# Retention layer and a second attention layer over 1024 tokens

A Trainium2 kernel in Tile, and a series of changes to it. Each change is traced through the code, then its result is given.

`trunk` does not issue instructions directly: a `Recorder` stands in for the engines, turns each call into an `Op`, and finds its `deps` from overlapping views of the same tile. The work runs in phases over halves of 512 tokens, with float32r high and low parts multiplied by `mm3` into PSUM banks of tags such as `ma`, `mb`, `z` and `o`, and with loads and stores on the sync queue. `in_turn_of_buffers` puts the ops into an order in which no tag has more live tiles than its `bufs`. `Plan` then models the five engines, keeps the tensor order fixed, admits an op only when its tile's turn and a slot have come, and chooses the shortest of three schedules. `rec.emit` issues that order under `tc.manual_schedule()`, and the build adds the semaphores and the slot waits.

## The inputs

The reference program's inputs, by name, type and shape:

~~~text
x: float32 [1, 1024, 1024]
ret_norm_pre: float32 [1, 1024]
ret_w_in: float32 [1, 1024, 6144]
ret_w_out: float32 [1, 2048, 1024]
ret_norm_post: float32 [1, 1024]
kv_norm: float32 [1024]
w_kv: float32 [1024, 3072]
sb_norm_pre: float32 [1, 1024]
sb_w_in: float32 [1, 1024, 3072]
sb_w_out: float32 [1, 2048, 1024]
sb_norm_post: float32 [1, 1024]
~~~

## The kernel

This version passes the check below. Parts that the changes do not touch are left out, as marked.

~~~python
import math
from contextlib import ExitStack
import numpy as np
import concourse.bass as bass
import concourse.tile as tile
from concourse import mybir
from concourse._compat import with_exitstack
F32 = mybir.dt.float32
F32R = mybir.dt.float32r
AF = mybir.ActivationFunctionType
ALU = mybir.AluOpType
D = 1024
SEQ = 1024
HT = 512
NH = 4
QK = 256
VD = 512
NPAIR = 4
EPS = 1e-6
GAMMA = [math.exp(math.log1p(-(2.0 ** (-5.0 - h)))) for h in range(NH)]
SKEW = 2
LEAD = 2
QSCALE = 1.0 / math.sqrt(128.0)
G_PRE, G_POST, G_KV, G_SB, G_SBPOST = range(5)
PEE, ACTE, DVEE, POOLE, SPE = range(5)
ENGINES = ("tensor", "scalar", "vector", "gpsimd", "sync")
LAG = {(PEE, ACTE): 37, (PEE, DVEE): 38, (PEE, SPE): 31, (PEE, POOLE): 60,
       (ACTE, PEE): 53, (ACTE, DVEE): 33, (ACTE, POOLE): 68, (ACTE, SPE): 26,
       (DVEE, PEE): 55, (DVEE, ACTE): 34, (DVEE, POOLE): 79, (DVEE, SPE): 28,
       (POOLE, PEE): 55, (POOLE, ACTE): 33, (POOLE, DVEE): 34, (POOLE, SPE): 27,
       (SPE, PEE): 40, (SPE, ACTE): 23, (SPE, DVEE): 24, (SPE, POOLE): 73}
OVERLAP = (0, 100, 80, 45, 0)
DMA_SPARE = 300.0
class Tile:
    def __init__(self, pool, shape, dt, name, tag=None, bufs=None, psum=False, dram=False):
        self.pool, self.shape, self.dt, self.name, self.tag, self.bufs = pool, list(shape), dt, name, tag, bufs
        self.psum, self.dram = psum, dram
        self.real, self.log, self.users, self.left = None, [], 0, 0
        self.at = None
        n = math.prod(self.shape[1:])
        self.grain = 64 if n > 64 else 1
        self.view = View(self, (), np.arange(n, dtype=np.int32).reshape([1] + self.shape[1:]))
    def ap(self):
        if self.real is None:
            kw = dict(tag=self.tag, bufs=self.bufs) if self.bufs else {}
            self.real = self.pool.tile(self.shape, self.dt, name=self.name, **kw)
        return self.real
class View:
    def __init__(self, tile, chain, cells):
        self.tile, self.chain, self.cells = tile, chain, cells
    def _to(self, step, cells):
        return View(self.tile, self.chain + (step,), cells)
    def __getitem__(self, k):
        ks = k if isinstance(k, tuple) else (k,)
        return self._to(("__getitem__", (k,), {}), self.cells[(slice(None),) + ks[1:]])
    def bitcast(self, dt):
        return self._to(("bitcast", (dt,), {}), self.cells)
    def unsqueeze(self, n):
        return self._to(("unsqueeze", (n,), {}), np.expand_dims(self.cells, n))
    def broadcast_to(self, shape):
        return self._to(("broadcast_to", (shape,), {}), self.cells)
    def rearrange(self, how, **kw):
        left, right = how.split("->")
        a, b = _groups(left), _groups(right)
        sizes = dict(kw)
        x = self.cells
        for g, n in zip(a, x.shape):
            known = math.prod(sizes[v] for v in g if v in sizes and v != "p")
            free = [v for v in g if v not in sizes]
            if free:
                sizes[free[0]] = n // known
        names = [v for g in a for v in g]
        x = x.reshape([sizes[v] for v in names])
# ... lines 74 to 76 left out
    def mask(self):
        t = self.tile
        if t.psum:
            return 1
        m = 0
        for c in np.unique(self.cells // t.grain):
            m |= 1 << int(c)
        return m
    def size(self):
        return self.cells.size
    def ap(self):
        x = self.tile.ap()
        for name, a, kw in self.chain:
            x = x[a[0]] if name == "__getitem__" else getattr(x, name)(*a, **kw)
        return x
def _groups(t):
    out, inner = [], None
    for w in t.replace("(", " ( ").replace(")", " ) ").split():
        if w == "(":
            inner = []
        elif w == ")":
            out.append(inner)
            inner = None
        elif inner is not None:
            inner.append(w)
        else:
            out.append([w])
    return out
def _real(x):
    return x.ap() if isinstance(x, View) else x
class Op:
    pass
class Recorder:
    def __init__(self, nc):
        self.nc, self.ops, self.last_weights = nc, [], None
        for e, name in enumerate(ENGINES):
            setattr(self, name, Engine(self, e, name))
    def tile(self, pool, shape, dt, name, **kw):
        return Tile(pool, shape, dt, name, **kw).view
    def add(self, engine, method, args, kw):
        o = Op()
        o.i, o.engine, o.method, o.args, o.kw = len(self.ops), engine, method, args, kw
        views = [x for x in list(args) + list(kw.values()) if isinstance(x, View)]
        out = args[0]
        o.deps, o.tiles = set(), []
        for x in views:
            if x.tile not in o.tiles:
                o.tiles.append(x.tile)
        for x in views:
            t, m, w = x.tile, x.mask(), x is out
            for j, jm, jw in t.log:
                if jm & m and (w or jw):
                    o.deps.add(j)
        for x in views:
# ... lines 131 to 134 left out
        o.deps.discard(o.i)
        self.cost(o, out, [x for x in views if x is not out])
        for t in o.tiles:
            t.users += 1
        self.ops.append(o)
    def cost(self, o, out, ins):
        e, m, kw = o.engine, o.method, o.kw
        n = out.size() if isinstance(out, View) else ins[0].size()
        psum = any(x.tile.psum for x in ins)
        small = sum(1 for x in ins[1:] if x.size() <= 4 < n)
        o.port, o.step = False, 0
        if e == SPE:
            o.bytes, o.store = n * 512, not isinstance(out, View) or out.tile.dram
            o.took = 385
            return
        if e == PEE:
            fp = ins[0].tile.dt == F32 and m == "transpose"
            w = (id(ins[0].tile), ins[0].chain) if m == "matmul" else (id(ins[0].tile), 0)
            key = (ins[0].tile.name, int(ins[0].cells.flat[0]))
            new, self.last_weights = key != self.last_weights, key
            if m == "transpose":
# ... lines 156 to 158 left out
            else:
                pace = n * 0.4434 if n >= 256 else max(n * 0.4434, 112 if new else 57)
            o.step, o.took = pace, pace + 162
            return
# ... lines 163 to 165 left out
        elif e == DVEE:
            if m == "tensor_tensor_scan":
                o.took, o.port = 225 + 2.0 * n, True
            elif m in ("tensor_tensor", "scalar_tensor_tensor"):
                two = sum(1 for x in ins if x.size() > 4) > 1
                o.port = two and not psum
                o.took = (208 if m[0] == "s" and not psum else 147) + 1.046 * n
            elif m == "bn_stats":
                o.took = 692
# ... lines 175 to 184 left out
        o.step = o.took - OVERLAP[e]
    def emit(self, order):
        for o in order:
            f = getattr(getattr(self.nc, ENGINES[o.engine]), o.method)
            f(*[_real(a) for a in o.args], **{k: _real(v) for k, v in o.kw.items()})
class Engine:
    def __init__(self, rec, e, name):
        self._rec, self._e, self._name = rec, e, name
    def __getattr__(self, method):
        return lambda *a, **kw: self._rec.add(self._e, method, a, kw)
def in_turn_of_buffers(ops):
    left, users = {}, {}
    for o in ops:
        for t in o.tiles:
            users[t] = users.get(t, 0) + 1
    live, placed, put, waiting = {}, [None] * len(ops), [], []
    def fits(o):
        if any(placed[j] is None for j in o.deps):
            return False
        return all(t in left or not t.bufs or live.get(t.tag, 0) < t.bufs for t in o.tiles)
    def place(o):
        placed[o.i] = len(put)
        put.append(o)
        for t in o.tiles:
            if t.bufs:
                if t not in left:
                    left[t] = users[t]
                    live[t.tag] = live.get(t.tag, 0) + 1
                left[t] -= 1
                if not left[t]:
                    live[t.tag] -= 1
    for o in ops:
        waiting.append(o)
        k = 0
        while k < len(waiting):
            if fits(waiting[k]):
                place(waiting.pop(k))
                k = 0
            else:
                k += 1
    assert not waiting
    for k, o in enumerate(put):
        o.deps = {placed[j] for j in o.deps}
    for k, o in enumerate(put):
        o.i = k
    return put
class Plan:
    def __init__(self, ops):
        self.ops = ops
        self.succ = [[] for _ in ops]
        for o in ops:
            for j in o.deps:
                self.succ[j].append(o.i)
        users, self.turn = {}, {}
        for o in ops:
            o.gets = [t for t in o.tiles if t.bufs]
            for t in o.tiles:
                if t.bufs:
                    if t not in users:
                        users[t] = []
                        self.turn.setdefault(t.tag, []).append(t)
                    users[t].append(o.i)
        self.users = users
        self.reuse = [[] for _ in ops]
        for seq in self.turn.values():
            for k in range(seq[0].bufs, len(seq)):
                first = users[seq[k]][0]
                ends = sorted((users[t] for t in seq[:k]), key=lambda u: u[-1])
                for j in ends[k - seq[0].bufs]:
                    if j < first:
                        self.reuse[j].append(first)
    def limits(self, when, end):
        late = [0.0] * len(self.ops)
        for o in reversed(self.ops):
            x = when[o.i] if o.engine == PEE else end
            took = 2800 if o.engine == SPE else o.took
            for j in self.succ[o.i]:
                x = min(x, late[j] - took - 40)
            for j in self.reuse[o.i]:
                x = min(x, late[j] - took - 40)
            late[o.i] = x
        return late
    def run(self, late, look=True):
        ops = self.ops
        n = len(ops)
        need = [len(o.deps) for o in ops]
        ready = [0.0] * n
        end = [0.0] * n
        start = [0.0] * n
        waiting = [[] for _ in ENGINES]
        pe = [o.i for o in ops if o.engine == PEE]
        at_pe = 0
        free = [0.0] * 5
        port = {DVEE: 0.0, POOLE: 0.0}
        server = 0.0
        slots = {tag: [0.0] * seq[0].bufs for tag, seq in self.turn.items()}
        next_turn = {tag: 0 for tag in self.turn}
        left = {t: len(u) for t, u in self.users.items()}
        last = dict.fromkeys(self.users, 0.0)
        since = {}
        for o in ops:
            if not need[o.i] and o.engine != PEE:
                waiting[o.engine].append(o.i)
        order = []
        def possible(i):
            o = ops[i]
            r = ready[i]
            for t in o.gets:
                if t in since:
                    r = max(r, since[t])
                    continue
                s = slots[t.tag]
                if not s or self.turn[t.tag][next_turn[t.tag]] is not t:
                    return None
                m = min(s) + 35
                if m > r:
                    r = m
            return r
        def best(e):
            if e == PEE:
                if at_pe == len(pe) or need[pe[at_pe]]:
                    return None
                r = possible(pe[at_pe])
                return None if r is None else (max(r, free[e]), pe[at_pe])
            c = []
            for i in waiting[e]:
                r = possible(i)
                if r is not None:
                    c.append((max(r, free[e]), late[i], i))
            if not c:
                return None
            t0 = min(c)[0]
            t, l, i = min((x for x in c if x[0] <= t0 + 30), key=lambda x: (x[1], x[2]))
            if look:
                step = 385 if e == SPE else ops[i].step
                for x in c:
                    if t < x[0] < t + step and x[1] < l and x[1] < t + step:
                        if l > x[0] + (385 if e == SPE else ops[x[2]].step):
                            t, l, i = x
                            step = 385 if e == SPE else ops[i].step
            return t, i
        while len(order) < n:
            pick = None
            for e in range(5):
                b = best(e)
                if b and (pick is None or b < pick):
                    pick = b
            assert pick, "nothing can go on"
            t, i = pick
            o = ops[i]
            e = o.engine
            if e == SPE:
                server = max(t + 1200, server) + o.bytes / 300.0
                end[i] = server + (217 if o.store else 717) + DMA_SPARE
                free[e] = t + 385
            else:
                took = o.took
                if o.port:
                    other = POOLE if e == DVEE else DVEE
                    if port[other] > t:
                        took += port[other] - t
                    port[e] = t + took - 60
                end[i] = t + took
                free[e] = t + (o.step if e == PEE else took - OVERLAP[e])
            start[i] = t
            order.append(i)
            if e == PEE:
                at_pe += 1
            else:
                waiting[e].remove(i)
            for tl in o.gets:
                if tl not in since:
                    s = slots[tl.tag]
                    since[tl] = min(s) + 35
                    s.remove(min(s))
                    next_turn[tl.tag] += 1
                left[tl] -= 1
                last[tl] = max(last[tl], end[i])
                if not left[tl]:
                    slots[tl.tag].append(last[tl])
            for j in self.succ[i]:
                need[j] -= 1
                f = ops[j].engine
                ready[j] = max(ready[j], end[i] + LAG[e, f] if e != f else free[e] if e == PEE else end[i] + 20)
                if not need[j] and ops[j].engine != PEE:
                    waiting[ops[j].engine].append(j)
        return order, start, end
    def best(self, rounds=3):
        ops = self.ops
        when, t = [0.0] * len(ops), 6000.0
        for o in ops:
            if o.engine == PEE:
                when[o.i] = t
                t += o.step
        found = None
        for _ in range(rounds):
            late = self.limits(when, t + 9000.0)
            order, start, end = self.run(late)
            if found is None or max(end) < found[0]:
                found = (max(end), [ops[i] for i in order], start)
            for o in ops:
                if o.engine == PEE:
                    when[o.i] = start[o.i]
                    t = start[o.i]
        return found
@with_exitstack
def trunk(ctx, tc, xT, wts, gains, trig, ident_in, cols, out):
    nc = rec = Recorder(tc.nc)
    sb = ctx.enter_context(tc.tile_pool(name="sb", bufs=1))
    ps = ctx.enter_context(tc.tile_pool(name="ps", bufs=1, space=bass.MemoryType.PSUM))
    dr = ctx.enter_context(tc.tile_pool(name="dr", bufs=1, space=bass.MemoryType.DRAM))
    BUFS = dict(xh=8, tab=2, wraw=6, whl=3, S=2, qk=1, v=4, vo=4, oT=1, A=5, sgn=2, AT=3,
                ko=2, sg=4, f2=6, acc=2, small=24, col=8, sc0=1, sc1=1, sc2=1, sc3=1, ma=2, mb=2, z=2, o=2)
    cnt = [0]
    def S(tag, shape, dt=F32):
        cnt[0] += 1
        return rec.tile(sb, [128] + list(shape), dt, f"{tag}{cnt[0]}", tag=tag, bufs=BUFS[tag])
    def PS(tag):
        cnt[0] += 1
        return rec.tile(ps, [128, 512], F32, f"p{tag}{cnt[0]}", tag=tag, bufs=BUFS[tag], psum=True)
    def DRAM(name, dt):
        return rec.tile(dr, [128, 1024], dt, name, dram=True)
    def hl(tag):
        return S(tag, [2, 512], F32R)
    def f32(ap):
        return ap.bitcast(F32)
    def dma(dst, src, eng=nc.sync):
        eng.dma_start(dst.bitcast(F32), src.bitcast(F32))
    V, A_, G, MM = nc.vector, nc.scalar, nc.gpsimd, nc.tensor.matmul
    gn = rec.tile(sb, [128, 48], F32, "gn")
    dma(gn[:, 0:40], gains)
    cc = rec.tile(sb, [128, 32], F32, "cc")
    mhalf = rec.tile(sb, [128, 8], F32, "mhalf")
    V.memset(mhalf[:], -0.5)
    warm = rec.tile(sb, [128, 8], F32, "warm")
    A_.activation(warm[:], mhalf[:], AF.Sigmoid)
    ident = rec.tile(sb, [128, 128], F32, "ident")
    identr = rec.tile(sb, [128, 128], F32R, "identr")
    onesr = rec.tile(sb, [128, 128], F32R, "onesr")
    ones = rec.tile(sb, [128, 128], F32, "ones")
    V.memset(ones[:], 1.0)
    banks4 = ("ma", "ma", "mb", "mb")
    def late_constants():
        dma(ident[:], ident_in)
        dma(cc[:], cols)
        V.tensor_copy(identr[:], ident[:])
        V.tensor_copy(onesr[:], ones[:])
    def gcol(which, c):
        return gn[:, which * 8 + c:which * 8 + c + 1]
# ... lines 434 to 442 left out
    def mm3(p, lh, ll, rh, rl, start, stop, goes_on=False):
        kw = dict(skip_group_check=True) if goes_on else {}
        MM(p, lh, rh, start=start, stop=False, **kw)
        MM(p, lh, rl, start=False, stop=False, **kw)
        MM(p, ll, rh, start=False, stop=stop, **kw)
    class Chunks(list):
        def __init__(self, chunks, pre=None):
            super().__init__(chunks)
            self.pre = pre
        def __getitem__(self, i):
            x = super().__getitem__(i)
            return Chunks(x, None if i.start else self.pre) if isinstance(i, slice) else x
        def __add__(self, other):
            turn = self[-2]
            def both():
                other.pre()
                turn()
            return Chunks(list(self)[:-2] + [both, self[-1]] + list(other), self.pre)
    def ahead(n, make):
        box = {}
        def get(u):
            if u < n and u not in box:
                box[u] = make(u)
            return box.get(u)
        return get
    def proj(base, xh, typ, evac, gain=None):
        box = {}
        get = ahead(4, lambda kk: unit(base + kk, gain(kk) if gain else None))
        def chunk(j):
# ... lines 472 to 478 left out
            for b in (2 * half, 2 * half + 1):
# ... lines 480 to 483 left out
                else:
                    n = slice(512 * c, 512 * c + 512)
                    mm3(banks[b][:], x[:, 0, bl], x[:, 1, bl], w[:, 0, n], w[:, 1, n], i == 0, i == 7)
            if j >= 12 and c:
                evac(2 * half, banks)
        return Chunks([lambda j=j: chunk(j) for j in range(16)], lambda: get(0))
    def outproj(base, oT, y_d, first, acc=None, tags=None):
        box = {}
        get = ahead(4, lambda ng: unit(base + ng))
        def sum_so_far(c):
            y = S("f2", [512])
            if not first:
                dma(y[:], y_d[c])
            return y
        sums = ahead(8, sum_so_far)
        def chunk(j):
# ... lines 500 to 504 left out
            if half == 0:
                box["p"] = PS(tags[c % 4] if tags and c < 4 else banks4[c % 4])
                sums(c)
                if not first:
                    sums(c + 1)
                    sums(c + 2)
# ... lines 511 to 520 left out
            dma(y_d[c], y[:])
            if acc is not None:
                sumsq(acc, y[:], c)
        return Chunks([lambda j=j: chunk(j) for j in range(16)], lambda: get(0))
    def merge(main, *sides, nxt=None):
        done = [0] * len(sides)
        for i, m in enumerate(main):
            if nxt and nxt.pre and i == len(main) - 2:
                nxt.pre()
            m()
            for k, (steps, lead, tail) in enumerate(sides):
                n = len(main) - lead - tail
                upto = min(len(steps), len(steps) * max(0, i + 1 - lead) // n)
                while done[k] < upto:
                    steps[done[k]]()
                    done[k] += 1
# ... lines 537 to 553 left out
    def diag(col):
        d = hl("sgn")
        for b in range(4):
            n = slice(128 * b, 128 * b + 128)
            V.tensor_scalar(d[:, 0, n], ident[:], col[:, b:b + 1], None, ALU.mult)
            V.scalar_tensor_tensor(d[:, 1, n], ident[:], col[:, b:b + 1], f32(d[:, 0, n]), ALU.mult, ALU.subtract)
        return d
    def keep_row(d):
        p = PS("z")
        for l in range(2):
            MM(p[:], onesr[:], d[:, l, :], start=l == 0, stop=l == 1)
        row = S("acc", [512])
        A_.activation(row[:], p[:], AF.Copy)
        return row
# ... lines 568 to 574 left out
    def flat(x):
        return x[:, :, :].rearrange("p a b -> p (a b)")
    st_d = [[DRAM(f"st{h}{d}", F32R) for d in range(2)] for h in range(NH)]
    y_d = [[rec.tile(dr, [128, 512], F32, f"y{t}{c}", dram=True) for c in range(8)] for t in range(2)]
# ... lines 579 to 584 left out
    def a_load(t, i, tag):
        raw = S(tag, [1024])
        dma(raw[:].rearrange("p (c t) -> p c t", c=2), xp[i][:, :, HT * t:HT * t + HT])
        return raw
    def a_prep(t):
        X = Ctx()
        X.xh, X.T, X.raw = [None] * 8, [None] * 4, [None] * 4
        X.cos, X.sin = S("tab", [512]), S("tab", [512])
        def tables():
            dma(X.cos[:], trig[0, :, HT * t:HT * t + HT])
            dma(X.sin[:], trig[1, :, HT * t:HT * t + HT])
        tags = ["A"] * 5 + ["AT"] * 3
        def norm(k):
            i, c = k % 4, k // 4
            if t and c == 0:
                X.raw[i] = a_load(t, i, "S")
                if i == 3:
# ... lines 602 to 642 left out
        def stat1():
            tables()
            first.col = rstd_col(first.acc)
        def stat2():
            first.d = diag(first.col)
        def stat3():
            X.row = keep_row(first.d)
        return X, first, [lambda k=k: load(k) for k in range(8)], \
            [stat1, stat2, stat3] + [lambda k=k: norm(k) for k in range(8)], [lambda i=i: sums(i) for i in range(4)]
    def a_stats(t):
        box = {}
        def sq(i):
            for k in (2 * i - 2, 2 * i - 1):
                if k < 0:
                    continue
                raw = box[k]
                if k == 0:
# ... lines 660 to 668 left out
        def col():
            box["col"] = rstd_col(box["acc"])
        def dia():
            box["d"] = diag(box["col"])
        def row():
            rowh[0] = keep_row(box["d"])
# ... lines 675 to 685 left out
    class AHead:
        def __init__(self, t, h, X):
            self.t, self.h, self.X, self.base = t, h, X, 16 * h
# ... lines 689 to 699 left out
        def vput(self, tb, src, c):
            x = self.v[tb] = hl("v")
            split((x[:, 0, :], x[:, 1, :]), src, c)
        def gput(self, tb, src):
            g = self.sg[tb] = S("sg", [512])
            A_.activation(g[:], src, AF.Sigmoid)
            V.tensor_tensor(g[:], src, g[:], ALU.mult)
        def first_v(self, X):
            self.v = [None] * 4
            def evac(n, bv):
                vc = S("small", [4])
                V.tensor_tensor(vc[:], X.col[:], cc[:, 4 * self.h:4 * self.h + 4], ALU.mult)
                for b in (n, n + 1):
                    self.vput(b, bv[b][:], vc[:, b:b + 1])
            return proj(self.base + 4, X.xh, "V", evac)
        def first_g(self):
            self.sg = [None] * 4
            def evac(n, bg):
                for b in (n, n + 1):
                    self.gput(b, bg[b][:])
            return proj(self.base + 8, self.X.xh, "V", evac)
        def vg(self):
            X, base, h = self.X, self.base, self.h
            self.v, self.sg = [None] * 4, [None] * 4
            box = {"S": [None, None]}
            def left(n, i):
                w = S("whl", [2, 1024], F32R)
                if n == 5:
# ... lines 728 to 730 left out
                    def load(which, kk):
                        raw = S("wraw", [512])
                        dma(raw[:], wts[base + 4 + 4 * which + kk, :, cl])
                        return raw[:]
# ... lines 735 to 755 left out
            def right(n, kt, tb):
                tl = slice(128 * tb, 128 * tb + 128)
                if n in (1, 2, 3):
                    x, o = X.xh[kt + (0 if n == 1 else 4)], 0 if n == 3 else 256
                    return [x[:, l, o + 128 * tb:o + 128 * tb + 128] for l in range(2)]
                return [X.T[kt][{5: 0, 6: 1, 7: 2, 4: 3}[n]][:, l, tl] for l in range(2)]
            def copy(p):
                c = S("f2", [512])
                A_.activation(c[:], p[:], AF.Copy)
                return c
            def plus(c, p):
                V.tensor_tensor(c[:], p[:], c[:], ALU.add)
                return c[:]
# ... lines 769 to 803 left out
        def out(self, y_d, acc=None, tags=None):
            return outproj(self.base + 12, lambda: self.oT, y_d, self.h == 0, acc, tags)
# ... lines 806 to 845 left out
            def state_in():
                for d in range(2):
                    s = hl("ko")
                    dma(flat(s), st_d[h][d][:])
                    self.state.append(s)
# ... lines 851 to 885 left out
        def begin(self):
            steps = self.mix()
            self.left = steps[self.nmix:]
            return steps[:self.nmix]
        def rest(self):
            return self.left if self.nmix else self.mix()
        def tail(self):
            return self.rest() + self.gate(), 1, 4
# ... lines 894 to 907 left out
        def stat1():
            box["col"] = rstd_col(acc[0])
        def stat2():
            box["d"] = diag(box["col"])
        def row():
            box["rows"] = keep_row(box["d"])
            box["acc"] = S("acc", [512])
        def load(k):
            y, raw = box[k] = pair(k) if t else (S("vo", [512]), S("vo", [512]))
            dma(y[:], y_d[k])
            dma(raw[:], xT[128 * k:128 * k + 128, HT * t:HT * t + HT])
        def add(k):
            c2, c = divmod(k, 2)
            y, raw = box[k]
            V.scalar_tensor_tensor(y[:], y[:], gcol(G_POST, k), box["rows"][:], ALU.mult, ALU.mult)
            (V if t else G).tensor_tensor(y[:], y[:], raw[:], ALU.add)
            dma(h_d[t][c2][:, 512 * c:512 * c + 512], y[:])
# ... lines 925 to 931 left out
        def stat3():
            colh[t] = rstd_col(box["acc"])
# ... lines 934 to 947 left out
    def pair(k):
        if k % 3 == 2:
            return S("tab", [512]), S("tab", [512])
        x = S("S", [2, 512])
        return x[:, 0], x[:, 1]
    def c_prep(t):
        X = Ctx()
# ... lines 955 to 965 left out
    def c_stats(t):
        box = {}
        def dia():
            box["d"] = diag(colh[t])
        def row():
            rowh[0] = keep_row(box["d"])
        return [dia, row]
    def gkq(kk):
        return [(512 * c + 256 * s, 512 * c + 256 * s + 256, gcol((G_KV, G_SB)[s], 2 * kk + c))
                for c in range(2) for s in range(2)]
    def gone(which):
        return lambda kk: [(512 * c, 512 * c + 512, gcol(which, 2 * kk + c)) for c in range(2)]
    class CPair:
        def __init__(self, t, pr, X):
            self.t, self.pr, self.X, self.base, self.off = t, pr, X, 64 + 16 * pr, HT * t
            self.oT = [None] * 4
            self.A = [[], []]
        def kqproj(self):
            self.kq = []
            def evac(n0, bk):
                if n0 == 0:
                    self.kqt = S("qk", [4, 2, 512], F32R)
                for n in (n0, n0 + 1):
                    x = self.kqt[:, n]
                    split((x[:, 0, :], x[:, 1, :]), bk[n][:], None if n < 2 else QSCALE)
                    self.kq.append(x)
                    if n < 2 and self.t == 0:
                        dma(k_d[2 * self.pr + n][:], flat(x))
            return proj(self.base, self.X.xh, "N", evac, gkq)
# ... lines 995 to 1007 left out
            def evac(n, bg):
                for b in (n, n + 1):
                    g = S("sg", [512])
                    A_.activation(g[:], bg[b][:], AF.Sigmoid)
                    V.tensor_tensor(g[:], bg[b][:], g[:], ALU.mult)
                    self.sg.append(g)
            return proj(self.base + 8, self.X.xh, "N", evac, gone(G_SB))
        def out(self, y_d, acc=None):
            return outproj(self.base + 12, lambda: self.oT, y_d, self.pr == 0, acc)
        def rows(self, hh):
            box = {}
            def row(tb, part):
                K, Q, off = self.kq[hh], self.kq[2 + hh], self.off
                if self.t and tb == 0 and part == 0:
                    box["Ko"] = hl("ko")
                    dma(flat(box["Ko"]), k_d[2 * self.pr + hh][:])
                w = 128 * tb + 128
                W = off + w
# ... lines 1026 to 1028 left out
                ql = slice(128 * tb, 128 * tb + 128)
                o, KK, ww = (0, box["Ko"], 512) if self.t and part == 0 else (off, K, w)
                p = PS("z")
                mm3(p[:, :ww], Q[:, 0, ql], Q[:, 1, ql], KK[:, 0, :ww], KK[:, 1, :ww], True, True)
# ... lines 1033 to 1042 left out
        def tail(self):
            self.gate0()
            st, gate = self.mix(1)
            return st + [gate], 3, 1
        def mix(self, hh):
            blocks = ([(0, s) for s in range(4)] if self.t else []) + [(1, s) for s in range(4)]
            nb = len(blocks)
            at, vv = [None] * nb, [None] * nb
            box = {}
            def turn(i):
                own, s = blocks[i]
                t0 = s if own else 0
                c0 = (self.off if own else 0) + 128 * s
                if not own:
                    vo = S("vo", [2, 256], F32R)
                    dma(flat(vo), v_d[self.pr][s][:, 512 * hh:512 * hh + 512])
# ... lines 1059 to 1062 left out
                for tb in range(t0, 4):
                    nc.tensor.transpose(p[:, 128 * tb:128 * tb + 128], self.A[hh][tb][:, c0:c0 + 128], ident[:])
                at[i] = hl("AT")
                tl = slice(128 * t0, 512)
                split((at[i][:, 0, tl], at[i][:, 1, tl]), p[:, tl])
            def mul(i):
                own, s = blocks[i]
                tl = slice(128 * s if own else 0, 512)
                if i == 0:
                    box["po"] = [PS("o"), PS("o")]
                vh, vl = vv[i]
                for e in range(2):
                    el = slice(128 * e, 128 * e + 128)
                    mm3(box["po"][e][:, tl], vh[:, el], vl[:, el], at[i][:, 0, tl], at[i][:, 1, tl], i == 0, i == nb - 1)
            def step(i):
                if i < nb:
                    turn(i)
                if i >= SKEW:
                    mul(i - SKEW)
# ... lines 1082 to 1092 left out
        def stat1():
            box["col"] = rstd_col(acc[0])
        def stat2():
            box["d"] = diag(box["col"])
        def row():
            box["rows"] = keep_row(box["d"])
        def load(k):
            c2, c = divmod(k, 2)
            y, raw = box[k] = pair(k)
            dma(y[:], y_d[k])
            dma(raw[:], h_d[t][c2][:, 512 * c:512 * c + 512])
        def add(k):
            y, raw = box[k]
            V.scalar_tensor_tensor(y[:], y[:], gcol(G_SBPOST, k), box["rows"][:], ALU.mult, ALU.mult)
            V.tensor_tensor(y[:], y[:], raw[:], ALU.add)
            dma(out[128 * k:128 * k + 128, HT * t:HT * t + HT], y[:])
        return [stat1, stat2, row] + in_turn(8, 2, load, add)
    def finish(t, P, y_d):
# ... lines 1111 to 1121 left out
        def fetch():
            f = S("oT", [8, 512])
            for c in range(8):
                dma(f[:, c], y_d[c])
                y.append(f[:, c])
        def chunk(th, c):
            ng, b = divmod(c, 2)
            tl = slice(256 * th, 256 * th + 256)
            p = PS(banks4[c % 4])
            for e in range(4):
                n = slice(256 * (e % 2) + 128 * b, 256 * (e % 2) + 128 * b + 128)
                x, o = w[ng][e // 2], P.oT[e]
                mm3(p[:, :256], x[:, 0, n], x[:, 1, n], o[:, 0, tl], o[:, 1, tl], e == 0, e == 3)
            V.tensor_tensor(y[c][:, tl], p[:, :256], y[c][:, tl], ALU.add)
            if c == 0:
                A_.activation(acc[:, tl], y[c][:, tl], AF.Square)
            else:
                q = S("f2", [512])
                A_.activation(q[:, :256], y[c][:, tl], AF.Square)
                (V if th else G).tensor_tensor(acc[:, tl], acc[:, tl], q[:, :256], ALU.add)
        def col(th):
            p = PS("z")
# ... lines 1144 to 1152 left out
        def row(th):
            box["row"] = PS("z")
            MM(box["row"][:, :256], ones[:], box["d"][:, :256], start=True, stop=True)
        def write(th, k):
            tl = slice(256 * th, 256 * th + 256)
            h = hs[k // 2][:, 512 * (k % 2) + 256 * th:512 * (k % 2) + 256 * th + 256]
            V.scalar_tensor_tensor(y[k][:, tl], y[k][:, tl], gcol(G_SBPOST, k), box["row"][:, :256], ALU.mult, ALU.mult)
            (G if th == 0 or k in (0, 2, 4) else V).tensor_tensor(y[k][:, tl], y[k][:, tl], h, ALU.add)
            dma(out[128 * k:128 * k + 128, HT * t + 256 * th:HT * t + 256 * th + 256], y[k][:, tl])
        def post(th):
            return [lambda: col(th), lambda: row(th)] + [lambda k=k: write(th, k) for k in range(8)]
# ... lines 1164 to 1166 left out
    def run():
# ... lines 1168 to 1170 left out
        def go(main, sides=None):
            if pend:
                m, s = pend.pop()
                merge(m, *(s() if s else []), nxt=main)
            if main is not None:
                pend.append((main, sides))
        for ip, (kind, t) in enumerate(phases):
            yd, last = y_d[ip % 2], None
            nxt = phases[ip + 1] if ip + 1 < len(phases) else None
            n0, n1, n2 = 4, 5, 2
            post3 = [post[:n0], post[n0:n0 + n1], post[n0 + n1:n0 + n1 + n2], post[n0 + n1 + n2:]]
# ... lines 1182 to 1184 left out
            for u in range(4):
                if kind == "A":
                    H = AHead(t, u, X)
                    if u == 0 and ip == 0:
                        main = H.first_v(first)
                        load[0]()
# ... lines 1191 to 1201 left out
                        H.nmix = 0
                        last = H
                        continue
                    elif u == 0:
                        go(H.qk())
                    else:
                        n = 7 if ip == 0 and u == 1 else 8
                        go(H.qk(), lambda L=last, n=n: [(L.rest(), 0, n), (L.gate(), 18 - n, 2)])
                        held = last.out(yd, None, None if u < 3 else ("ma",) * 4)
                        go(held if u < 3 else held[:4],
                           lambda H=H, L=last, u=u, side=(pre if u == 2 and nxt[0] == "A" else post[:5] if u == 1 else post[7:10] if u == 2 else pre, 0, 2 if u < 3 else 0):
                           [(L.give, 0, 12 if u < 3 else 0), side, (H.scores(), 5, 1) if u < 3 else ([], 0, 0)])
                        held = held[4:]
                    H.nmix = 3 if t else 2
                    go(H.vg(), lambda H=H, u=u, more=post[5:7] if u == 1 else post[10:] if u == 2 else []:
                       [([], 0, 0) if 0 < u < 3 else (H.scores(), 3, 15), (H.begin(), 20, 0), (more, 4, 8)])
                    last = H
                else:
                    P = CPair(t, u, X)
                    if u == 0:
                        go(P.kqproj())
                        go(P.vproj(), lambda P=P: [(P.rows(0), 2, 0), (post3[0], 5, 0)])
                    else:
                        def ends(L=last, more=post3[2] if u == 1 else []):
                            L.gate0()
                            st, gate = L.mix(1)
                            return [(st + [gate], 6, 2), (more, 0, 4)]
                        go(P.kqproj(), ends)
                        held = last.out(yd)
                        if u < 3:
                            go(held + P.vproj(), lambda P=P, more=(post3[3], 4, 0) if u == 1 else (pre, 8, 8): [(P.rows(0), 4, 8), more])
                        else:
                            go(P.vproj(), lambda P=P: [(P.rows(0), 4, 4)])
                    def weigh(P=P, u=u):
                        st, gate = P.mix(0)
                        P.gate0 = gate
                        return [(st + P.rows(1), 5 if u == 0 else 0, 0), (post3[1] if u == 0 else [], 2, 0)]
                    go(P.gproj(), weigh)
                    last = P
            acc = []
            if nxt:
                go(held, lambda L=last: [L.tail(), (load[:n], 0, 0)])
                X, load = (a_prep if nxt[0] == "A" else c_prep)(nxt[1])
                X.row = rowh[0]
                n = len(load) // 2
                go(last.out(yd, acc), lambda L=last, load=load, n=n: [(L.give if kind == "A" else [], 0, 12), (load[n:], 0, 4)])
                post = (a_post if kind == "A" else c_post)(t, yd, acc)
            else:
                go(None)
                prep, fetch, (first, second), post = finish(t, last, yd)
                merge(held, last.tail(), (prep, 0, 0))
                fetch()
                merge(first)
                merge(second, (post(0), 1, 1))
                for s in post(1):
                    s()
    run()
    end, order, start = Plan(in_turn_of_buffers(rec.ops)).best()
    with tc.manual_schedule():
        rec.emit(order)
def _shape_constants():
    half = QK // 2
    inv = (np.float32(1.0) / (np.float32(10000.0) ** (np.arange(half, dtype=np.float32) / np.float32(half)))).astype(np.float32)
    ang = (np.arange(SEQ, dtype=np.float32)[None, :] * inv[:, None]).astype(np.float32)
    trig = np.stack([np.cos(ang.astype(np.float64)), np.sin(ang.astype(np.float64))]).astype(np.float32)
    cols = np.zeros((128, 32), np.float64)
    p = np.arange(128, dtype=np.float64)
    for h in range(NH):
        for b in range(4):
            lg = math.log1p(-(2.0 ** (-5.0 - h)))
            t = 128 * b + p
            cols[:, 4 * h + b] = np.exp(-lg * t)
            cols[:, 16 + 4 * h + b] = EPS * 256.0 * np.exp(-2.0 * lg * t)
    return trig, np.eye(128, dtype=np.float32), cols.astype(np.float32)
def _in_units(w):
    return w.reshape(4, 2, 128, 512).transpose(0, 2, 1, 3).reshape(4, 128, 1024)
def _out_units(w):
    return w.reshape(4, 128, 4, 256).transpose(2, 1, 0, 3).reshape(4, 128, 1024)
def kernel(x, ret_norm_pre, ret_w_in, ret_w_out, ret_norm_post, kv_norm, w_kv,
           sb_norm_pre, sb_w_in, sb_w_out, sb_norm_post):
    import concourse.bacc as bacc
    from concourse.bass_utils import run_bass_kernel_spmd
    x = np.asarray(x)
    wi, wo = np.asarray(ret_w_in)[0], np.asarray(ret_w_out)[0]
    wk, si, so = np.asarray(w_kv), np.asarray(sb_w_in)[0], np.asarray(sb_w_out)[0]
    units = []
    for h in range(NH):
        a, b = 256 * h, 512 * h
        units += [_in_units(np.concatenate([wi[:, a:a + 256], wi[:, 1024 + a:1280 + a]], axis=1)),
                  _in_units(wi[:, 2048 + b:2560 + b]), _in_units(wi[:, 4096 + b:4608 + b]),
                  _out_units(wo[b:b + 512])]
    for p in range(NPAIR):
        a, b = 256 * p, 512 * p
        units += [_in_units(np.concatenate([wk[:, a:a + 256], si[:, a:a + 256]], axis=1)),
                  _in_units(wk[:, 1024 + b:1536 + b]), _in_units(si[:, 1024 + b:1536 + b]),
                  _out_units(so[b:b + 512])]
    gains = np.stack([np.asarray(g).reshape(8, 128) for g in
                      (ret_norm_pre, ret_norm_post, kv_norm, sb_norm_pre, sb_norm_post)])
    trig, ident, cols = _shape_constants()
# ... lines 1301 to 1310 left out
    for name, a in ins.items():
        arrays[f"in_{name}_dram"] = a
        args.append(nc.dram_tensor(f"in_{name}_dram", a.shape, mybir.dt.from_np(a.dtype), kind="ExternalInput").ap())
    args.append(nc.dram_tensor("out_0_dram", (D, SEQ), F32, kind="ExternalOutput").ap())
# ... lines 1315 to 1319 left out
~~~

## The check

Each version is built for the chip and then run in the instruction-level simulator with its race detector on. The run must end, and the outputs must be finite and agree with the reference within bounds. A version can fail by a data race (a PSUM bank conflict among them), a semaphore race, a deadlock, NaN or inf, wrong values, a read of memory that it has not written, or a refusal by the build. The simulator fills memory that was never written with NaN and refuses most reads of bytes that still belong to an earlier tile. Tile gives a tile its slot at its first write; tiles of one tag take their slots in the order in which the code first writes them, while other ready work may be reordered; a deadlock over slots is found when the kernel is built.

## Change 1, to the kernel above

~~~diff
--- before.py
+++ after.py
@@ -242,6 +242,7 @@
                 if t.bufs:
                     if t not in users:
                         users[t] = []
+                        o.gets.append(t)
                         self.turn.setdefault(t.tag, []).append(t)
                     users[t].append(o.i)
         self.users = users
~~~

The change appends a tile to `o.gets` at its first user, after `o.gets` has been filled from `o.tiles`. Two things are to be checked: whether `left[tl]` in `Plan.run` reaches zero exactly at each tile's last user, and whether the emitted order first writes a tile only where a slot of its tag can be free by then.

`o.gets` already holds every tile of `o.tiles` that has `bufs`, so the appended tile stands in it twice at its first user. `left` starts at `len(u)`, one count per using op, but the first user now runs `left[tl] -= 1` twice. The count reaches zero at the last user but one, and `slots[tl.tag].append(last[tl])` returns a slot whose tile is still to be used. The last user makes it -1, which returns nothing.

`possible` therefore admits a seventh `wraw` load against 6 slots and a third `ma` bank against 2. Believing those slots free, `run` goes on to place later loads and matmuls, and ops that use them, ahead of the uncounted readers.

In the build the sync queue stops at the `wraw` DMA, 6 of 6 held, and the tensor queue at the `ma` matmul, 2 of 2 held. The Trainium skill's page "PSUM — Partial Sum Buffer" calls the other compute queues strict FIFO. The freeing readers stand there behind ops that need work queued behind those two heads, so the circle is closed.

Verdict: it deadlocks.

Result: the version deadlocked.

~~~text
DeadlockException: Deadlock detected!
Tile wraw429_2051 (needed by I-2052, InstDMACopy from kernel.py::189) is waiting for a slot of tag 'wraw' of pool 'sb' (bufs=6); all of that tag's slots are held by wraw388_1868, wraw389_1875, wraw405_1938, wraw406_1944, wraw423_1986, wraw424_1996.
Tile pma398_2214 (needed by I-2215, InstMatmult from kernel.py::189) is waiting for a slot of tag 'ma' of pool 'ps' (bufs=2); all of that tag's slots are held by pma365_2044, pma376_2101.
If the tiles on a line above must be live at the same time, raise bufs= for their tag or give some of them another tag.
  line 1316, in kernel: with tile.TileContext(nc) as tc:
~~~

## Change 2, to the kernel above

~~~diff
--- before.py
+++ after.py
@@ -237,7 +237,7 @@
                 self.succ[j].append(o.i)
         users, self.turn = {}, {}
         for o in ops:
-            o.gets = [t for t in o.tiles if t.bufs]
+            o.gets, o.puts = [], []
             for t in o.tiles:
                 if t.bufs:
                     if t not in users:
~~~

The change starts `o.gets` and a new `o.puts` as empty lists in `Plan.__init__` and adds no statement that fills them. Two things are to be checked: whether `possible` still holds an op back until `slots` has room for its tile, and whether the emitted order first writes the tiles of each tag so that every slot wait can be met.

With `o.gets` empty, `for t in o.gets` in `possible` runs zero times and the function returns `ready[i]`. The loop over `o.gets` in `run` never removes an entry from `slots` and never advances `next_turn`. `self.reuse` still shapes `late`, but `late` only ranks candidates. No op is held back for a slot.

A load of `wts` into a fresh `wraw` tile has no `deps`, so it is ready at 0.0, and the sync engine can take one every 385. One `mm3` of 512 columns alone takes 3 × 227 on the tensor engine. Loads run ahead, and the engine that first writes a `whl` takes a fourth one as soon as its data is there.

In the build the sync queue stops at a seventh `wraw`, 6 of 6 held. That engine's queue, kept in the emitted order by `tc.manual_schedule()`, stops at a fourth `whl`, 3 of 3 held. Those three wait for matmuls; the tensor queue keeps its order in `ops` and needs input made behind the two heads. Nothing is released.

Verdict: it deadlocks.

Result: the version deadlocked.

~~~text
DeadlockException: Deadlock detected!
Tile wraw76_194 (needed by I-195, InstDMACopy from kernel.py::189) is waiting for a slot of tag 'wraw' of pool 'sb' (bufs=6); all of that tag's slots are held by wraw57_151, wraw61_156, wraw62_162, wraw66_167, wraw67_173, wraw75_178.
Tile whl65_354 (needed by I-355, InstActivation from kernel.py::189) is waiting for a slot of tag 'whl' of pool 'sb' (bufs=3); all of that tag's slots are held by whl51_278, whl55_303, whl60_328.
If the tiles on a line above must be live at the same time, raise bufs= for their tag or give some of them another tag.
  line 1315, in kernel: with tile.TileContext(nc) as tc:
~~~

## Change 3, to the kernel above

This one passes the check and is taken as given; later changes start from it.

~~~diff
--- before.py
+++ after.py
@@ -231,6 +231,7 @@
 class Plan:
     def __init__(self, ops):
         self.ops = ops
+        n = len(ops)
         self.succ = [[] for _ in ops]
         for o in ops:
             for j in o.deps:
@@ -386,10 +387,12 @@
                 if o.engine == PEE:
                     when[o.i] = start[o.i]
                     t = start[o.i]
+            print('sched', max(end), 'last pe', t)
         return found
 @with_exitstack
 def trunk(ctx, tc, xT, wts, gains, trig, ident_in, cols, out):
-    nc = rec = Recorder(tc.nc)
+    rec = Recorder(tc.nc)
+    nc = rec
     sb = ctx.enter_context(tc.tile_pool(name="sb", bufs=1))
     ps = ctx.enter_context(tc.tile_pool(name="ps", bufs=1, space=bass.MemoryType.PSUM))
     dr = ctx.enter_context(tc.tile_pool(name="dr", bufs=1, space=bass.MemoryType.DRAM))
~~~

## Change 4, on top of change 3

~~~diff
--- before.py
+++ after.py
@@ -238,11 +238,12 @@
                 self.succ[j].append(o.i)
         users, self.turn = {}, {}
         for o in ops:
-            o.gets = [t for t in o.tiles if t.bufs]
+            o.gets, o.puts = [], []
             for t in o.tiles:
                 if t.bufs:
                     if t not in users:
                         users[t] = []
+                        o.gets.append(t)
                         self.turn.setdefault(t.tag, []).append(t)
                     users[t].append(o.i)
         self.users = users
@@ -282,7 +283,6 @@
         next_turn = {tag: 0 for tag in self.turn}
         left = {t: len(u) for t, u in self.users.items()}
         last = dict.fromkeys(self.users, 0.0)
-        since = {}
         for o in ops:
             if not need[o.i] and o.engine != PEE:
                 waiting[o.engine].append(o.i)
@@ -291,9 +291,6 @@
             o = ops[i]
             r = ready[i]
             for t in o.gets:
-                if t in since:
-                    r = max(r, since[t])
-                    continue
                 s = slots[t.tag]
                 if not s or self.turn[t.tag][next_turn[t.tag]] is not t:
                     return None
@@ -354,19 +351,18 @@
             else:
                 waiting[e].remove(i)
             for tl in o.gets:
-                if tl not in since:
-                    s = slots[tl.tag]
-                    since[tl] = min(s) + 35
-                    s.remove(min(s))
-                    next_turn[tl.tag] += 1
-                left[tl] -= 1
-                last[tl] = max(last[tl], end[i])
-                if not left[tl]:
-                    slots[tl.tag].append(last[tl])
+                s = slots[tl.tag]
+                s.remove(min(s))
+                next_turn[tl.tag] += 1
+            for tl in o.tiles:
+                if tl.bufs:
+                    left[tl] -= 1
+                    last[tl] = max(last[tl], end[i])
+                    if not left[tl]:
+                        slots[tl.tag].append(last[tl])
             for j in self.succ[i]:
                 need[j] -= 1
-                f = ops[j].engine
-                ready[j] = max(ready[j], end[i] + LAG[e, f] if e != f else free[e] if e == PEE else end[i] + 20)
+                ready[j] = max(ready[j], end[i] + (LAG[e, ops[j].engine] if e != ops[j].engine else 20 if e == SPE else 0))
                 if not need[j] and ops[j].engine != PEE:
                     waiting[ops[j].engine].append(j)
         return order, start, end
~~~

The change lists a tile in `o.gets` only at its first user in `ops`, drops `since`, counts `left` over `o.tiles`, and alters same-engine `ready` times. Two things are to be checked: whether every later user of a tile, including writers of disjoint parts, is placed after the op that takes its slot, and whether `left` returns each slot to `slots` only after the tile's last user.

For `k % 3` other than 2, `pair` makes one `S` tile of `[2, 512]` and hands out `x[:, 0]` and `x[:, 1]`. In the `load` that reads `xT`, `dma(y[:], y_d[k])` is the tile's first user and alone lists it in `o.gets`. `dma(raw[:], xT[...])` writes the other half. With `grain` 64 the masks are chunks 0–7 and 8–15, so `Recorder.add` orders neither after the other, and `xT` is no `View`. The second DMA has no `deps` and nothing in `o.gets`, so `possible` gives 0.0 for it from the start.

`left` drops once per using op over `o.tiles`, so a slot returns only after the last user. That place holds.

When slot-bound loads must wait, `best` places this DMA among the earliest loads, phases before its turn. In the build it is a first write to a third `S` tile, and 2 of 2 slots are held. Under `tc.manual_schedule()` sync keeps the emitted order, so it issues nothing behind it. The remaining users of the two held tiles depend on those later loads, so neither slot is freed.

Verdict: it deadlocks.

Result: the version deadlocked.

~~~text
DeadlockException: Deadlock detected!
Tile S1561_140 (needed by I-141, InstDMACopy from kernel.py::189) is waiting for a slot of tag 'S' of pool 'sb' (bufs=2); all of that tag's slots are held by S13_81, S3_77.
If the tiles on a line above must be live at the same time, raise bufs= for their tag or give some of them another tag.
  line 1314, in kernel: with tile.TileContext(nc) as tc:
~~~
